# Attention head pipeline: the order of score, transpose, value product and background work in each trip

A Trainium2 kernel in Tile, reviewed for correctness before it was run.

## The reference

~~~python
import math
import jax, jax.numpy as jnp
from jax import lax
import numpy as np
D_MODEL = 1024
BATCH = 1
SEQ = 1024
DEPTH = 2
N_META = 16
N_MIXERS = 2
N_ATTN_LAYERS = (DEPTH + 1) // 2
N_GLA_LAYERS = DEPTH // 2
DA_HEADS = 8
DA_HEAD_DIM = D_MODEL // DA_HEADS // 2
DA_V_DIM = 2 * DA_HEAD_DIM
Q_BLOCK = 128
GLA_HEADS = 4
GLA_KEY_DIM = D_MODEL // 2
GLA_VAL_DIM = D_MODEL
GLA_HK = GLA_KEY_DIM // GLA_HEADS
GLA_HV = GLA_VAL_DIM // GLA_HEADS
GLA_GATE_RANK = 16
GLA_GATE_NORM = 16.0
GLA_CHUNK = 64
GLA_IN_DIM = 2 * GLA_KEY_DIM + 2 * GLA_VAL_DIM + GLA_GATE_RANK
D_FF = 4 * D_MODEL
EPS = 1e-6
kernel_name = "hybrid_diffattn_gla_sqrelu"
def rmsnorm(x, w):
    xf = x.astype(jnp.float32)
    y = xf * lax.rsqrt(jnp.mean(xf * xf, axis=-1, keepdims=True) + EPS)
    return (y * w.astype(jnp.float32)).astype(x.dtype)
def lambda_init_for(layer_idx):
    return 0.8 - 0.6 * math.exp(-0.3 * layer_idx)
def alibi_slopes(n_heads):
    return 2.0 ** (-8.0 * jnp.arange(1, n_heads + 1, dtype=jnp.float32) / n_heads)
def diff_attention(x, w_in, lam_params, subln_w, w_out, lambda_init):
    B, L, _ = x.shape
    q, k, v = jnp.split(x @ w_in, [D_MODEL, 2 * D_MODEL], axis=-1)
    q = q.reshape(B, L, DA_HEADS, 2, DA_HEAD_DIM)
    k = k.reshape(B, L, DA_HEADS, 2, DA_HEAD_DIM)
    v = v.reshape(B, L, DA_HEADS, DA_V_DIM)
    lp = lam_params.astype(jnp.float32)
    lam = jnp.exp(jnp.sum(lp[0] * lp[1])) - jnp.exp(jnp.sum(lp[2] * lp[3])) + lambda_init
    slopes = alibi_slopes(DA_HEADS)[None, :, None, None, None]
    scale = DA_HEAD_DIM ** -0.5
    bounds = [(0, N_META)] + [(s, min(s + Q_BLOCK, L)) for s in range(N_META, L, Q_BLOCK)]
    outs = []
    for s, e in bounds:
        qb = q[:, s:e]
        kb = k[:, :e]
        vb = v[:, :e]
        scores = jnp.einsum('bqhcd,bkhcd->bhcqk', qb, kb).astype(jnp.float32) * scale
        dist = (jnp.arange(s, e)[:, None] - jnp.arange(e)[None, :]).astype(jnp.float32)
        scores = jnp.where(dist >= 0.0, scores - slopes * dist, -jnp.inf)
        p = jax.nn.softmax(scores, axis=-1)
        attn = p[:, :, 0] - lam * p[:, :, 1]
        outs.append(jnp.einsum('bhqk,bkhe->bqhe', attn.astype(vb.dtype), vb))
    o = jnp.concatenate(outs, axis=1)
    o = rmsnorm(o, subln_w) * (1.0 - lambda_init)
    return o.reshape(B, L, DA_HEADS * DA_V_DIM) @ w_out
def gla_chunk(S, q, k, v, glog):
    C = q.shape[2]
    b = jnp.cumsum(glog, axis=2)
    causal = jnp.tril(jnp.ones((C, C), dtype=bool))
    diff = b[:, :, :, None, :] - b[:, :, None, :, :]
    decay = jnp.exp(jnp.where(causal[:, :, None], diff, -jnp.inf))
    a = jnp.einsum('bhid,bhjd,bhijd->bhij', q, k, decay)
    o = jnp.einsum('bhij,bhje->bhie', a, v) + jnp.einsum('bhid,bhde->bhie', q * jnp.exp(b), S)
    b_last = b[:, :, -1:, :]
    S = jnp.exp(b_last[:, :, 0, :, None]) * S + jnp.einsum('bhjd,bhje->bhde', k * jnp.exp(b_last - b), v)
    return S, o
def gla(x, w_in, w_gate_up, gate_bias, norm_w, w_out):
    B, L, _ = x.shape
    splits = [GLA_KEY_DIM, 2 * GLA_KEY_DIM, 2 * GLA_KEY_DIM + GLA_VAL_DIM, 2 * GLA_KEY_DIM + 2 * GLA_VAL_DIM]
    q, k, v, g, gz = jnp.split(x @ w_in, splits, axis=-1)
    glog = jax.nn.log_sigmoid((gz @ w_gate_up + gate_bias).astype(jnp.float32)) / GLA_GATE_NORM
    def heads(t, d):
        return t.reshape(B, L, GLA_HEADS, d).transpose(0, 2, 1, 3).astype(jnp.float32)
    q = heads(q, GLA_HK) * (GLA_HK ** -0.5)
    k = heads(k, GLA_HK)
    v = heads(v, GLA_HV)
    glog = heads(glog, GLA_HK)
    S0 = jnp.zeros((B, GLA_HEADS, GLA_HK, GLA_HV), jnp.float32)
    S, o_meta = gla_chunk(S0, q[:, :, :N_META], k[:, :, :N_META], v[:, :, :N_META], glog[:, :, :N_META])
    n_real = L - N_META
    n_chunks = n_real // GLA_CHUNK
    def to_chunks(t):
        t = t[:, :, N_META:]
        return t.reshape(B, GLA_HEADS, n_chunks, GLA_CHUNK, t.shape[-1]).transpose(2, 0, 1, 3, 4)
    def step(state, inp):
        return gla_chunk(state, *inp)
    _, o_real = lax.scan(step, S, (to_chunks(q), to_chunks(k), to_chunks(v), to_chunks(glog)))
    o_real = o_real.transpose(1, 2, 0, 3, 4).reshape(B, GLA_HEADS, n_real, GLA_HV)
    o = jnp.concatenate([o_meta, o_real], axis=2).transpose(0, 2, 1, 3)
    o = rmsnorm(o, norm_w) * jax.nn.silu(g.reshape(B, L, GLA_HEADS, GLA_HV).astype(jnp.float32))
    return o.reshape(B, L, GLA_VAL_DIM).astype(x.dtype) @ w_out
def sq_relu_mlp(x, w_up, w_down):
    return jnp.square(jax.nn.relu(x @ w_up)) @ w_down
def setup_inputs(seed: int = 0) -> dict:
    key = jax.random.key(seed)
    ks = jax.random.split(key, 17)
    def nrm(k, shape, scale):
        return jax.random.normal(k, shape, jnp.float32) * scale
    return {
        "x": nrm(ks[0], (BATCH, SEQ, D_MODEL), 1.0),
        "meta_tokens": nrm(ks[1], (N_META, D_MODEL), 1.0),
        "mix_norm_w": 1.0 + nrm(ks[2], (DEPTH, D_MODEL), 0.02),
        "attn_w_in": nrm(ks[3], (N_ATTN_LAYERS, D_MODEL, 3 * D_MODEL), D_MODEL ** -0.5),
        "attn_lambda": nrm(ks[4], (N_ATTN_LAYERS, 4, DA_HEAD_DIM), 0.1),
        "attn_subln_w": 1.0 + nrm(ks[5], (N_ATTN_LAYERS, DA_V_DIM), 0.02),
        "attn_w_out": nrm(ks[6], (N_ATTN_LAYERS, DA_HEADS * DA_V_DIM, D_MODEL), (DA_HEADS * DA_V_DIM) ** -0.5),
        "gla_w_in": nrm(ks[7], (N_GLA_LAYERS, D_MODEL, GLA_IN_DIM), D_MODEL ** -0.5),
        "gla_w_gate_up": nrm(ks[8], (N_GLA_LAYERS, GLA_GATE_RANK, GLA_KEY_DIM), GLA_GATE_RANK ** -0.5),
        "gla_gate_bias": nrm(ks[9], (N_GLA_LAYERS, GLA_KEY_DIM), 0.02),
        "gla_norm_w": 1.0 + nrm(ks[10], (N_GLA_LAYERS, GLA_HV), 0.02),
        "gla_w_out": nrm(ks[11], (N_GLA_LAYERS, GLA_VAL_DIM, D_MODEL), GLA_VAL_DIM ** -0.5),
        "mlp_norm_w": 1.0 + nrm(ks[12], (DEPTH, D_MODEL), 0.02),
        "mlp_w_up": nrm(ks[13], (DEPTH, D_MODEL, D_FF), D_MODEL ** -0.5),
        "mlp_w_down": nrm(ks[14], (DEPTH, D_FF, D_MODEL), D_FF ** -0.5),
        "final_norm_w": 1.0 + nrm(ks[15], (D_MODEL,), 0.02),
    }
def reference(x, meta_tokens, mix_norm_w, attn_w_in, attn_lambda, attn_subln_w, attn_w_out,
              gla_w_in, gla_w_gate_up, gla_gate_bias, gla_norm_w, gla_w_out,
              mlp_norm_w, mlp_w_up, mlp_w_down, final_norm_w):
    B = x.shape[0]
    meta = jnp.broadcast_to(meta_tokens[None].astype(x.dtype), (B, N_META, D_MODEL))
    h = jnp.concatenate([meta, x], axis=1)
    for i in range(DEPTH):
        hn = rmsnorm(h, mix_norm_w[i])
        j = i // N_MIXERS
        if i % N_MIXERS == 0:
            h = h + diff_attention(hn, attn_w_in[j], attn_lambda[j], attn_subln_w[j], attn_w_out[j],
                                   lambda_init_for(i))
        else:
            h = h + gla(hn, gla_w_in[j], gla_w_gate_up[j], gla_gate_bias[j], gla_norm_w[j], gla_w_out[j])
        h = h + sq_relu_mlp(rmsnorm(h, mlp_norm_w[i]), mlp_w_up[i], mlp_w_down[i])
    return rmsnorm(h[:, N_META:], final_norm_w)
_drawn_inputs = setup_inputs
def setup_inputs(seed=0):
    import zlib
    import numpy as np
    out = dict(_drawn_inputs(seed))
    spreads = {}
    factors = {'attn_lambda': 4.83,
     'attn_subln_w': 2.917,
     'gla_gate_bias': 8.0,
     'gla_norm_w': 25.826,
     'final_norm_w': 8.161,
     'mlp_norm_w': 3.04}
    for name, (base, spread) in spreads.items():
        noise = np.random.default_rng([zlib.crc32(name.encode()), seed]).standard_normal(out[name].shape)
        drawn = base * np.exp(spread * noise) if base else spread * noise
        out[name] = __import__('jax').numpy.asarray(drawn.astype(out[name].dtype))
    for name, factor in factors.items():
        out[name] = (out[name] * factor).astype(out[name].dtype)
    return out
~~~

## The kernel before

This version passed the check below.

Parts that the change does not touch are left out, as marked.

~~~python
import math
from contextlib import ExitStack
import concourse.bass as bass
import concourse.tile as tile
from concourse import mybir
from concourse._compat import with_exitstack
F32 = mybir.dt.float32
F32R = mybir.dt.float32r
I32 = mybir.dt.int32
U8 = mybir.dt.uint8
AF = mybir.ActivationFunctionType
ALU = mybir.AluOpType
AX = mybir.AxisListType
P = 128
D = 1024
KT = D // P
NMETA = 16
SEQ = 1024
L = SEQ + NMETA
NH = 8
GH = 4
EPS = 1e-6
LAM0 = 0.2
QUADS = (1, 4, 16)
CH3 = ((0, 348), (348, 346), (694, 346))
CH2 = ((16, 512), (528, 512))
SP_MIXW, SP_MLPW, SP_FINW, SP_SUBW, SP_GB, SP_GNW, SP_N = 0, 16, 32, 40, 41, 45, 47
# ... lines 28 to 33 left out
XB = tuple(range(22, 32)) + tuple(range(34, 40))
HB = (32, 33, 16, 17, 18, 19, 20, 21)
NP = 3
PAIRS = ((0, 3), (1, 4), (2, 5), (6, 7))
KPERM = (0, 1, 2, 6, 3, 4, 5, 7)
CT = ((0, 512), (512, 512))
CTAIL = ((0, 512), (512, 256), (768, 256))
@with_exitstack
def tile_hybrid_trunk(ctx, tc, hT, win, lamp, wout, gwin, gwz, gwup, gwout, wup, wdn, wdl,
# ... lines 43 to 48 left out
    cpool = ctx.enter_context(tc.tile_pool(name="cpool", bufs=1))
    spool = ctx.enter_context(tc.tile_pool(name="spool", bufs=1))
    wpool = ctx.enter_context(tc.tile_pool(name="wpool", bufs=2))
    tpool = ctx.enter_context(tc.tile_pool(name="tpool", bufs=4))
    mpool = ctx.enter_context(tc.tile_pool(name="mpool", bufs=2))
    dpool = ctx.enter_context(tc.tile_pool(name="dpool", bufs=1, space=bass.MemoryType.DRAM))
    ppool = ctx.enter_context(tc.tile_pool(name="ppool", bufs=1, space=bass.MemoryType.PSUM))
    def slot(i, name, dt=F32, shape=(P, L)):
        return spool.tile(list(shape), dt, tag=f"s{i}", name=nm(name))
    BANKS = {"pj": 2, "s": 3, "tp": 2, "o": 1}
    PS = ppool.tile([P, 8, 512], F32, name="PS")
# ... lines 60 to 65 left out
    ALLB = ["pj", "pj", "s", "s", "s", "tp", "tp", "o"]
# ... lines 67 to 74 left out
    def tmp(name):
        return tpool.tile([P, 520], F32, tag="tmp", name=nm(name))
    ident = cpool.tile([P, P], F32, name="ident")
    ones = cpool.tile([P, P], F32, name="ones")
    sm = cpool.tile([P, SP_N], F32, name="sm")
    nsd = cpool.tile([P, L], F32, tag="dist", name="nsd")
    one_b = cpool.tile([P, 1], F32, name="one_b")
    nc.scalar.preload_act_table_set("natural_log_exp_and_others")
    nc.vector.memset(one_b, 1.0)
    eps_b = cpool.tile([P, 1], F32, name="eps_b")
# ... lines 85 to 107 left out
    def w_dma(n):
        if n < len(units) and n not in raws:
# ... lines 110 to 114 left out
            raw = wpool.tile([P, KT * P], F32, tag="raw", name=nm("raw"))
            dst = raw[:, :w]
            if len(src.shape) == 3:
                dst = dst.rearrange("p (m c) -> p m c", m=src.shape[1])
            nc.sync.dma_start(dst, src)
            raws[n] = raw
    def w_split(n, alloc=None):
        if n >= len(units) or n in split:
            return
        w = units[n][1]
# ... lines 125 to 128 left out
        if alloc is None:
            wh = wpool.tile([P, KT * P], F32R, tag="wh", name=nm("wh"))
# ... lines 131 to 138 left out
            wl = wpool.tile([P, KT * P], F32R, tag="wl", name=nm("wl"))
# ... lines 140 to 153 left out
    def mm3(ps, w, wc, xs, c0, n, k0=0, k1=None):
        wh, wl = w
        k1 = len(xs) if k1 is None else k1
        for j in range(k0, k1):
            xh, xl = xs[j]
# ... lines 159 to 161 left out
            nc.tensor.matmul(ps[:, :n], wh[:, w0:w0 + P], xl[:, c0:c0 + n], start=False,
                             stop=j == len(xs) - 1)
    KCOLS = [k * P for k in range(KT)]
    def proj(xs, chunks, evict, bank, done=None, ahead=True, cuts=()):
        w = w_use(ahead)
        for c0, n in chunks:
# ... lines 168 to 174 left out
            evict(ps, c0, n)
            if c0 + n == L and done is not None:
                done()
            yield
    def proj_k(get_x, chunks, evicts, bank, mid=None):
        w = [w_use() for _ in evicts]
        pss = [[bank() for _ in chunks] for _ in evicts]
        for k in range(KT):
            x = get_x(k)
            for u in range(len(evicts)):
                for (c0, n), ps in zip(chunks, pss[u]):
                    for pi, (wi, xi) in enumerate(((0, 0), (1, 0), (0, 1))):
                        nc.tensor.matmul(ps[:, :n], w[u][wi][:, k * P:(k + 1) * P], x[xi][:, c0:c0 + n],
                                         start=k == 0 and pi == 0, stop=k == KT - 1 and pi == 2)
        if mid is not None:
            mid()
# ... lines 191 to 206 left out
    def new_acc():
        return cpool.tile([P, L], F32, tag="rs", name=nm("rs"))
# ... lines 209 to 230 left out
    def small_rs(ssq, add, cnt, lo, hi):
        w = mpool.tile([P, 16], F32, tag="nrm_w", name=nm("nw"))
        r = mpool.tile([P, 16], F32, tag="nrm_r", name=nm("nr"))
        t = mpool.tile([P, 16], F32, tag="nrm_t", name=nm("nt"))
# ... lines 235 to 249 left out
    for n in range(2):
        raws[n] = wpool.tile([P, KT * P], F32, tag="raw", name=nm("raw"))
        early.append((wpool.tile([P, KT * P], F32R, tag="wh", name=nm("wh")),
                      wpool.tile([P, KT * P], F32R, tag="wl", name=nm("wl"))))
# ... lines 254 to 275 left out
    for m in range(KT):
# ... lines 277 to 280 left out
        elif m == 2:
            early_split(0, 256, W7)
            early_split(1, 256, W7)
        xs.append(make_x(hs[m], SP_MIXW + m, 2 * m, 2 * m + 1))
    acc = rs = new_acc()
    osp = [dpool.tile([P, 2, L], F32, tag=f"osp{h}", name=f"osp{h}") for h in range(NH)]
    LO, HI = slice(0, 64), slice(64, 128)
    subw = cpool.tile([P, 1], F32, name="subw")
    nlam = cpool.tile([P, 1], F32, name="nlam")
# ... lines 290 to 297 left out
    def split_q(h, q):
        b = 16 + 8 * (h % 2)
        Q = [slot(b + c, "Q", F32R) for c in range(2)]
# ... lines 301 to 305 left out
    def split_k(h, k):
        b = 16 + 8 * (h % 2)
        KH = [slot(b + 2 + c, "KH", F32R) for c in range(2)]
        KL = [slot(b + 4 + c, "KL", F32R) for c in range(2)]
# ... lines 310 to 315 left out
    def turn_v(h, v):
        V = slot(16 + 8 * (h % 2) + 6, "V", F32, (P, 8, P))
        Vm = mpool.tile([P, P], F32, tag="vm", name=nm("vm"))
# ... lines 319 to 341 left out
    class Head:
        def __init__(self, h, R):
            self.h, self.R = h, R
            self.sums = mpool.tile([P, 2, 9], F32, tag="sums", name=nm("sums"))
            self.ssq = mpool.tile([P, 9], F32, tag="ssq", name=nm("ssq"))
            self.e, self.pt, self.osb = {}, {}, {}
        def score(self, i):
            if i == 0 and self.h > 0:
                nc.scalar.mul(nsd, nsd, 0.5)
            Q, (KH, KL), sums = self.R["Q"], self.R["K"], self.sums
# ... lines 352 to 355 left out
            st4 = mpool.tile([P, 16], F32, tag="mx", name=nm("mx"))
# ... lines 357 to 359 left out
            for c in range(2):
                for j, (c0, n) in enumerate(chs):
# ... lines 362 to 364 left out
                    nc.tensor.matmul(ps[:, :w], Q[c][:, q0:q0 + P], KL[c][:, c0:c0 + w], start=False, stop=True)
                    last = j == len(chs) - 1
                    nc.vector.tensor_tensor_reduce(
                        e[c][:, c0:c0 + n], ps[:, :n], nsd[:, off + c0:off + c0 + n], 1.0,
# ... lines 369 to 379 left out
            self.e[i] = e[0]
        def turn(self, i):
            a = self.e.pop(i)
            blocks = [(NMETA + P * b, b) for b in range(i)] + [(0, -1)]
            res = []
            for g in range(0, len(blocks), 4):
                part = blocks[g:g + 4]
                tp = psum("tp")
                pt = tmp("pt")
                w = P * len(part)
                if i == 0:
                    nc.tensor.transpose(tp[:NMETA, :P], a[:, 0:NMETA], ident)
# ... lines 392 to 397 left out
            self.pt[i] = res
        def av(self, i):
            V, Vm = self.R["V"]
            res = self.pt.pop(i)
            o = psum("o")
            n = len(res)
            for d, (pt, j, b) in enumerate(res):
                s = slice(j * P, (j + 1) * P)
# ... lines 406 to 419 left out
        def norm(self, lo, hi):
# ... lines 421 to 424 left out
            idx = list(range(lo, hi))
            while idx:
                part, idx = idx[:4], idx[4:]
                tp = psum("tp")
# ... lines 429 to 444 left out
    def first_ev(ev):
        return lambda ps, c0, n: late.append((ev, ps, c0, n))
    late = []
    for m in range(KT):
# ... lines 449 to 466 left out
    lq = mpool.tile([P, 4], F32, tag="lam", name="lq", bufs=1)
# ... lines 468 to 470 left out
                                       lp[:, 128 * j + 64:128 * j + 128], ALU.mult, ALU.mult,
                                       accum_out=lq[:, j:j + 1])
    nc.scalar.activation(lq[:, 0:2], lq[:, 0:2], AF.Exp)
    nc.vector.tensor_sub(lq[:, 2:3], lq[:, 1:2], lq[:, 0:1])
    nc.vector.tensor_scalar(nlam, lq[:, 2:3], LAM0, None, ALU.subtract)
    nc.vector.tensor_scalar(subw, sm[:, SP_SUBW:SP_SUBW + 1], 1.0 - LAM0, None, ALU.mult)
    def reload(src, j, base, n=L):
        oh = slot(base[2 * j], "oh", F32R, (P, n))
        ol = slot(base[2 * j + 1], "ol", F32R, (P, n))
        nc.sync.dma_start(oh.bitcast(F32), src[:, 0, :])
        nc.sync.dma_start(ol.bitcast(F32), src[:, 1, :])
        return oh, ol
    class Cfg:
        def __init__(self, os, hsl, ops, tw):
            self.os, self.hsl, self.ops, self.tw = os, hsl, ops, tw
            self.subs = [(0, 260), (260, 260)] if tw == 520 else [(0, 512)]
            self.chunks = CH3 if tw == 520 else CT
            self.C = os[7:11]
            self.wop = list(os[11:16]) + list(hsl[2:4])
            self.raw = hsl[0:2]
            self.ring = (ops[0:16], os)
            self.acc = list(ops[16:20]) + list(hsl)
        def place(self, p):
            if p == 3:
                return list(self.os[:7])
            o = self.ops
            return [o[p], o[3 + 2 * p], o[4 + 2 * p], o[9 + 2 * p], o[10 + 2 * p]] + (
                [o[15 + 2 * p], o[16 + 2 * p]] if p < 2 else [o[19], "dist"])
    cfg0 = Cfg(tuple(range(16)), (32, 33, 16, 17), XB + (18, 19, 20, 21), 520)
    cfg1 = Cfg((8, 9, 10, 11) + XB[:12], (1, 2, 12, 13), (0, 3, 4, 5, 6, 7, 14, 15) + HB + XB[12:], 512)
    cfgs = (cfg0, cfg1)
    def op_slot(i, name):
        if i == "dist":
            return cpool.tile([P, L], F32R, tag="dist", name=nm(name))
        return slot(i, name, F32R)
    def build_pair(cfg, p, xa, xb):
        tw = cfg.tw
        S0, Ha, La, Hb, Lb, H1, L1 = [op_slot(i, "xop") for i in cfg.place(p)]
        t0, t1, al = slice(0, tw), slice(tw, 2 * tw), slice(0, 2 * tw)
        T1, T2, T3, T4 = [tmp("T")[:, :tw] for _ in range(4)]
        nc.vector.tensor_sub(T1, xa[:, t1], xa[:, t0])
        split_to(S0[:, t0], S0[:, t1], xa[:, t0])
        nc.vector.tensor_sub(T2, xb[:, t1], T1)
        split_to(Ha[:, t1], La[:, t1], T2)
        nc.vector.tensor_sub(T3, xb[:, t1], xa[:, t1])
        split_to(Hb[:, t0], Lb[:, t0], T3)
        nc.vector.tensor_sub(T4, xb[:, t0], T2)
        split_to(H1[:, al], L1[:, al], xb[:, al])
        split_to(Hb[:, t1], Lb[:, t1], T4)
        split_to(Ha[:, t0], La[:, t0], T1)
        return {"B11": (S0[:, t0], S0[:, t1]), "T1": (Ha[:, t0], La[:, t0]), "T2": (Ha[:, t1], La[:, t1]),
                "T3": (Hb[:, t0], Lb[:, t0]), "T4": (Hb[:, t1], Lb[:, t1]),
                "B21": (H1[:, t0], L1[:, t0]), "B22": (H1[:, t1], L1[:, t1])}
    class OutProj:
        def __init__(self, cfg, osrc, on, hsrc, hm, wcol, kpart):
            self.__dict__.update(locals())
            self.os, self.hs, self.xw, self.X = {}, {}, {}, [None] * 4
            self.sq = None
            self.chunks = cfg.chunks
            self.s = slice(0, 2 * cfg.tw)
        def load_o(self, j):
            self.os[j] = reload(self.osrc[j], j, self.cfg.os, self.on)
        def new_o(self, j):
            self.os[j] = (slot(self.cfg.os[2 * j], "oh", F32R, (P, self.on)),
                          slot(self.cfg.os[2 * j + 1], "ol", F32R, (P, self.on)))
        def put_o(self, j, t, c0, n):
            oh, ol = self.os[j]
            nc.scalar.copy(oh[:, c0:c0 + n], t[:, :n])
            nc.vector.tensor_sub(ol[:, c0:c0 + n], t[:, :n], oh[:, c0:c0 + n].bitcast(F32))
        def load_h(self, m):
            a, b, c, d = self.cfg.hsl
            h = slot((a, b, c, d, a, d, b, a)[m], "h")
            nc.sync.dma_start(h[:, self.s], self.hsrc[m])
            self.hs[m] = h
        def run(self, m, w, wc, ks, bank):
            h = self.hs[m]
            if m >= 6:
                self.xw[m] = slot(self.cfg.C[m - 4], "xw")
            for c0, n in self.chunks:
                ps = bank()
                mm3(ps, w, wc, [self.os[k] for k in ks], c0, n)
                nc.vector.tensor_add(h[:, c0:c0 + n], ps[:, :n], h[:, c0:c0 + n])
                if m >= 6:
                    nc.scalar.activation(self.xw[m][:, c0:c0 + n], h[:, c0:c0 + n], AF.Copy, scale=self.wc(m))
                yield
        def wc(self, m):
            return sm[:, self.wcol + m:self.wcol + m + 1]
        def partial(self):
            for m in range(NP):
                self.load_h(m)
                w = w_use()
                yield from self.run(m, w, KCOLS, range(self.kpart), bank_pj)
        def squares(self, m):
            tw = self.cfg.tw
            if self.sq is None:
                self.sq = new_acc()
            feed(self.sq, m == 0, self.hs[m], [(0, tw), (tw, tw)])
        def finish_m(self, m):
            h = self.hs[m]
            nc.sync.dma_start(self.hm[m], h[:, self.s])
            if m < KT - 1:
                self.squares(m)
            if m < 6:
                nc.scalar.activation(h[:, self.s], h[:, self.s], AF.Copy, scale=self.wc(m))
                self.xw[m] = h
            for p, (a, b) in enumerate(PAIRS):
                if m == b:
                    self.X[p] = build_pair(self.cfg, p, self.xw[a], self.xw[b])
        def rest(self, hook):
            wB = w_use(ahead=False)
            nk = KT - self.kpart
            for m in (0, 3, 1, 4, 2, 5, 6, 7):
                if m < NP:
                    drain(self.run(m, wB, [(m * nk + q) * P for q in range(nk)], range(self.kpart, KT), bank_any))
                else:
                    self.load_h(m)
                    drain(self.run(m, w_use(), KCOLS, range(KT), bank_any))
                if m == KT - 1:
                    hook()
                self.finish_m(m)
            self.squares(KT - 1)
    def up_raw(layer, p):
        cfg = cfgs[layer]
        r = []
        for e in range(2):
            if p % 2 == 0:
                t = wpool.tile([P, KT * P], F32, tag="raw", name=nm("raw"))
            else:
                t = slot(cfg.raw[e], "raw", F32, (P, KT * P))
            nc.sync.dma_start(t, wup[layer, 2 * p + e])
            r.append(t)
        return r
    hm0 = [dpool.tile([P, L], F32, tag=f"hm0{m}", name=f"hm0{m}") for m in range(KT)]
    hm1 = [dpool.tile([P, SEQ], F32, tag=f"hm1{m}", name=f"hm1{m}") for m in range(KT)]
    op0 = OutProj(cfg0, osp, L, [hT[m * P:(m + 1) * P, :] for m in range(KT)], hm0, SP_MLPW, 7)
    def tail0():
        for j in range(7):
            op0.load_o(j)
            yield
    R = R0
    prev = []
    for h in range(NH):
        hd = Head(h, R)
        R = {}
        fill = att_project(h + 1, R) if h + 1 < NH else tail0()
        for i in range(9):
            prev.append((hd, i))
            sc = hd.score(i)
            for step in "FSFSTFA":
                if step == "T" and len(prev) > 2:
                    prev[0][0].turn(prev[0][1])
                elif step == "S":
                    next(sc, None)
                elif step == "F":
                    next(fill, None)
                elif step == "A" and len(prev) > 2:
                    o, j = prev.pop(0)
                    o.av(j)
    while prev:
        o, j = prev.pop(0)
        o.turn(j)
        o.av(j)
    drain(fill)
    drain(op0.partial())
    DORD = (5, 1, 6, 7, 3, 4, 2)
    INTO = {5: (1, 1), 3: (0, 1), 1: (0, 0), 6: (0, 1), 7: (1, 1), 4: (1, 0), 2: (0, 0)}
    WSRC = {5: ("A21", "A22"), 1: ("A11",), 6: (), 7: ("A22",), 3: ("A12",), 4: ("A22",), 2: ("A12",)}
    QUART = ("A11", "A12", "A21", "A22")
    NP2 = 16
    class Down:
        def __init__(self, layer, op, cfg, xd, hook):
            self.__dict__.update(locals())
            self.tw, self.ns = cfg.tw, len(cfg.subs)
            self.half = (slice(0, cfg.tw), slice(cfg.tw, 2 * cfg.tw))
            self.acc, self.S, self.W, self.X, self.R, self.st = {}, {}, {}, {}, {}, {}
            self.nr = self.nw = self.nx = self.nd = 0
            self.rawp, self.wp, self.stage, self.nsum, self.adds = [], 1, {}, 0, []
            if self.ns == 2:
                self.more = {6, 7}
                self.kept = {5: ((1, 1), (0, 1)), 7: ((1, 1), (1, 0))}
            else:
                self.more = {6, 7, 3, 4}
                self.kept = {5: ((1, 1),)}
            steps = [(i, kp) for i in DORD for kp in range(NP2)]
            self.xseq = steps
            self.wseq = steps[:96] + ([(2, mp, q) for mp in range(4) for q in range(4)] if self.ns == 2
                                      else steps[96:])
            self.rseq = []
            for i in DORD[:6]:
                self.rseq += [(i, h, a) for h in range(8) for a in WSRC[i]]
            self.rseq += [(2, h, "A12") for h in range(8)]
            self.xring = list(cfg.os[11:14]) + [cfg.os[15]] + list(cfg.os[7:11]) + list(cfg.os[:7]) + [cfg.os[14]]
        def bank(self, i, mp):
            if self.ns == 2:
                return (0, 4, 2, 6)[mp]
            return ((0, 2, 6, 7), (1, 3, 4, 5))[i in (1, 6, 7, 4)][mp]
        def raw_place(self, n):
            if n in (2, 3):
                return self.cfg.hsl[n - 2]
            return None if self.rseq[n][0] in (4, 2) or n % 4 < 2 else self.cfg.ops[8 + n % 2]
        def raw(self, upto, done=None):
            while self.nr < min(upto, len(self.rseq)):
                n = self.nr
                i, h, a = self.rseq[n]
                at = self.raw_place(n)
                if at is None and done is not None and len(self.rawp) >= 2 and self.rawp[-2] >= done:
                    return
                if at is None:
                    self.rawp.append(n)
                    t = wpool.tile([P, KT * P], F32, tag="raw", name=nm("raw"))
                else:
                    t = slot(at, "raw", F32, (P, KT * P))
                if i == 2 and self.ns == 2:
                    nc.sync.dma_start(t, wdl[h])
                else:
                    nc.sync.dma_start(t, wdn[self.layer, QUART.index(a), h])
                self.R[i, h, a] = t
                self.nr += 1
        def raw_of(self, i, j, a):
            return self.R[i, j // 2, a][:, 512 * (j % 2):512 * (j % 2) + 512]
        def w_place(self, n):
            o = self.cfg.ops
            if n >= 96 and self.ns == 1:
                k = n - 96
                if k < 8:
                    return o[k]
                if k < 12:
                    return o[2 + k]
            if n in (2, 3):
                return self.cfg.hsl[n]
            if n < 80 and n % 8 >= 4:
                return o[6 + n % 8]
            return None
        def sum_w(self, upto):
            while self.nsum < min(upto, 80):
                n = self.nsum
                i, j = self.wseq[n]
                if n > self.nw and i in (5, 7, 3) and self.rneed(n) > self.nr:
                    return
                if i in (5, 7, 3):
                    self.raw(self.rneed(n))
                if i == 5:
                    if j % 2 == 0:
                        self.S[j // 2] = slot(self.cfg.ops[j // 2], "S", F32, (P, 2, 512))
                    nc.vector.tensor_add(self.S[j // 2][:, j % 2, :], self.raw_of(5, j, "A21"),
                                         self.raw_of(5, j, "A22"))
                elif i in (7, 3):
                    src = self.raw_of(i, j, WSRC[i][0])
                    nc.vector.tensor_sub(src, src, self.S[j // 2][:, j % 2, :])
                self.nsum += 1
        def make_w(self, upto):
            while self.nw < min(upto, len(self.wseq)):
                n = self.nw
                it = self.wseq[n]
                i = it[0]
                j = it[1] if len(it) == 2 else 4 * it[1] + it[2]
                nr = self.rneed(n)
                self.raw(nr)
                at = self.w_place(n)
                if at is None:
                    self.wp = 1 - self.wp
                    o = wpool.tile([P, KT * P], F32R, tag=("wh", "wl")[self.wp], name=nm("wop"))
                else:
                    o = slot(at, "wop", F32R, (P, KT * P))
                self.sum_w(n + 2)
                if i in (5, 6):
                    src = self.S[j // 2][:, j % 2, :]
                else:
                    src = self.raw_of(i, j, WSRC[i][0])
                split_to(o[:, :512], o[:, 512:], src)
                if i == 1:
                    S = self.S[j // 2][:, j % 2, :]
                    nc.vector.tensor_sub(S, S, src)
                self.W[it] = o
                self.nw += 1
                if j % 2 == 1:
                    self.raw(nr - len(WSRC[i]) + 4, nr - len(WSRC[i]))
        def rneed(self, n):
            i = DORD[n // 16]
            c = sum(8 * len(WSRC[q]) for q in DORD[:n // 16])
            return c + len(WSRC[i]) * ((n % 16) // 2 + 1)
        def dma_x(self, upto):
            while self.nd < min(upto, 112):
                i, kp = self.xseq[self.nd]
                n = self.nd
                if n < 4:
                    at, v = self.cfg.os[14], n % 2
                else:
                    at, v = self.cfg.ops[14 + n // 2 % 2], n % 2
                if at not in self.stage:
                    self.stage[at] = slot(at, "xr", F32, (P, 2, self.tw))
                t = self.stage[at][:, v, :]
                nc.sync.dma_start(t, self.xd[i][kp])
                self.X[i, kp] = t
                self.nd += 1
        def make_x(self, upto):
            tw = self.tw
            while self.nx < min(upto, 112):
                i, kp = self.xseq[self.nx]
                self.dma_x(self.nx + 1)
# ... lines 771 to 784 left out
        def mul(self, i, kp, mp, subs, banks, more):
            W = self.W[(i, kp)] if (i, kp) in self.W else self.W[i, mp, kp // 4]
            wc = (mp if (i, kp) in self.W else kp % 4) * P
            X, tw = self.X[i, kp], self.tw
            for q, (wo, xo) in enumerate(((0, 0), (512, 0), (0, tw))):
                for (c0, n), b in zip(subs, banks):
                    nc.tensor.matmul(PS[:, b, :n], W[:, wo + wc:wo + wc + P], X[:, xo + c0:xo + c0 + n],
                                     start=kp == 0 and q == 0 and not more, stop=kp == NP2 - 1 and q == 2,
                                     skip_group_check=more)
        def part(self, e, mp, h, c0=0, n=None):
# ... lines 795 to 805 left out
        def add_kept(self):
            t, e, mp, h = self.adds.pop(0)
            a = self.part(e, mp, h)
            nc.vector.tensor_add(a, a, t)
# ... lines 810 to 813 left out
        def run(self):
            ns, subs = self.ns, self.cfg.subs
            t = 0
            for i in DORD[:6]:
                for kp in range(NP2):
                    for mp in range(4):
                        b = self.bank(i, mp)
                        self.mul(i, kp, mp, subs, range(b, b + ns), i in self.more)
                        if kp == NP2 - 1:
                            self.evict(i, mp, 0, b, ns, subs[0][1])
                    if i == 1 and kp < 8:
                        self.load_acc((kp // 2) + 4 * (kp % 2), 1)
                    elif i == 1 and kp < 12:
                        self.load_acc(kp - 4, 0)
                    elif i == 6 and kp < 4:
                        self.load_acc(kp, 0)
                    if self.adds and i in (1, 3) and kp >= (6 if i == 1 else 2):
                        self.add_kept()
                    self.hook(self, i, kp)
# ... lines 833 to 847 left out
            else:
                for s in range(2):
                    sub = [(256 * s, 256)]
                    for j in range(64):
                        kp, mp = (j // 4, j % 4) if s == 0 else (j % 16, j // 16)
                        if s == 0 and mp == 0:
                            self.make_w(96 + kp + 8)
                            self.make_x(96 + kp + 8)
# ... lines 856 to 860 left out
    PROD = {1: ("A11", "B11"), 2: ("A12", "B21"), 3: ("S4", "B22"), 4: ("A22", "T4"), 5: ("S1", "T1"),
# ... lines 862 to 872 left out
    def mlp(layer, op, cfg, hook):
        tw, subs = cfg.tw, cfg.subs
        xd = {i: [dpool.tile([P, tw], F32, tag=f"xd{i}_{p}", name=nm("xd")) for p in range(NP2)] for i in DORD}
        dn = Down(layer, op, cfg, xd, hook)
        ns = len(subs)
        raw, wops, S = {}, {}, {}
        ring = [0]
# ... lines 880 to 907 left out
        def wop_next():
            if made[0] == len(make):
                return
            i, p = make[made[0]]
            made[0] += 1
            kind, t = places[ring[0] % len(places)]
            ring[0] += 1
            if kind == "w":
                o = wpool.tile([P, KT * P], F32R, tag=t, name=nm("wop"))
# ... lines 917 to 919 left out
            if i == 1:
                sums(p, "S1")
            elif i == 2 and p != 1 and p + 1 < NP2:
                get_raw(p + 1)
            name = PROD[i][0]
# ... lines 925 to 936 left out
            elif (i, p) == (3, 0):
                get_raw(2)
            elif i == (7 if p > 1 else 4) and 0 < p < NP2 - 1:
                sums(p + 1, "S1")
        def part(ps, o, x, c0, n, kp, start, stop, more):
            xh, xl = x
            for q, (wi, xi) in enumerate(((0, xh), (512, xh), (0, xl))):
                nc.tensor.matmul(ps[:, :n], o[:, wi + kp * P:wi + (kp + 1) * P], xi[:, c0:c0 + n],
                                 start=start and q == 0, stop=stop and q == 2, skip_group_check=more)
        def early():
            first.append(used[0])
            for _ in range(3):
                wop_next()
        op.rest(early)
        X = op.X
# ... lines 952 to 957 left out
        def product(i, p, k0=0, k1=4):
            o, b = wops[i, p], bank_of(i, p)
            for si, (c0, n) in enumerate(subs):
                for kp in range(k0, k1):
                    part(PS[:, b + si, :], o, X[kp][PROD[i][1]], c0, n, kp, kp == 0 and i in (1, 2, 5),
                         kp == 3, i not in (1, 2, 5))
        C = {}
# ... lines 965 to 967 left out
        def gate(p, e, half, src=None):
            c = flat(C[p][e][:, half])
            nc.vector.scalar_tensor_tensor(c, c if src is None else src, 0.0, flat(rs2[:, half]), ALU.max, ALU.mult)
            h = C[p][e][:, half]
            due.append((t + 1, lambda: nc.scalar.activation(h, h, AF.Square)))
        def spill_pair(p):
            C0, C1 = C.pop(p)
            sub = nc.vector.tensor_sub
            T1, T2, T3, T4 = [tmp("T")[:, :tw] for _ in range(4)]
# ... lines 977 to 987 left out
        def after(i, p):
# ... lines 989 to 997 left out
            elif i == 7:
                nc.scalar.copy(flat(C1[:, g]), ps)
                add(flat(C1[:, g]), banks(bank_of(5, p), ns, subs[0][1]), flat(C1[:, g]))
                pend.append((p, 1, g))
            elif i == 2:
                add(flat(C0[:, f]), ps, flat(C0[:, f]))
                pend.append((p, 0, f))
            elif i == 4:
                gate(p, 1, f, ps)
# ... lines 1007 to 1009 left out
            if rs_done[0]:
                while pend:
                    gate(*pend.pop(0))
            if i == 3:
                due.append((t + 2, lambda: spill_pair(p)))
            settle(t)
        due = []
# ... lines 1017 to 1023 left out
        def rs_bank():
            return PS[:, next(free), :]
        for _ in range(len(lead) - 3):
            wop_next()
        for kp in range(4):
# ... lines 1029 to 1035 left out
        ahead = 7
        t = len(lead)
        for x in seq:
            if isinstance(x, str):
# ... lines 1040 to 1054 left out
    hsp = [dpool.tile([P, SEQ], F32, tag=f"hsp{m}", name=f"hsp{m}") for m in range(KT)]
# ... lines 1056 to 1070 left out
    def hook0(dn, i, k):
        if i == 4 and k % 2 == 1 and k < 14:
            to_x(dn, k // 2, 1)
        elif i == 2:
# ... lines 1075 to 1089 left out
    gsp = [dpool.tile([P, 2, SEQ], F32, tag=f"gsp{m}", name=f"gsp{m}") for m in range(KT)]
    gm = cpool.tile([P, L], F32, tag="dist", name="gla_misc")
    masks = slot(12, "masks", U8, (P, len(QUADS), 192))
    for li in range(len(QUADS)):
        mraw = tpool.tile([P, 192], I32, tag="tmp", name=nm("mraw"))
        nc.sync.dma_start(mraw, masks_d[:, li, :])
        nc.vector.tensor_copy(masks[:, li, :], mraw)
    REAL = slice(NMETA, L)
    gz = slot(0, "gz", F32R)
    nc.gpsimd.memset(gz.bitcast(F32), 0.0)
    ZA, ZB, ZC = slice(0, 16), slice(32, 48), slice(64, 80)
# ... lines 1101 to 1116 left out
    def gla_qk(hd, R):
# ... lines 1118 to 1125 left out
        wg = mpool.tile([16, P], F32, tag="wg", name=nm("wg"), bufs=1)
# ... lines 1127 to 1151 left out
    def gla_vg(hd, R):
        V = [slot(3 + e, "gV", F32, (P, 4, 256)) for e in range(2)]
        Vm = mpool.tile([NMETA, 256], F32, tag="vm", name=nm("gvm"))
        G = []
        R.update(V=V, Vm=Vm, G=G)
        def turn(v, e):
            for g in range(2):
                tp = psum("tp")
# ... lines 1160 to 1167 left out
        for e in range(2):
            v = slot(13 + e, "gv")
            yield from proj(xs, CH3, ev_rs(v), bank_pj, lambda: turn(v, e), cuts=(4,))
        def gate(g, e):
            t = slot(13 + e, "gt")
# ... lines 1173 to 1179 left out
        for e in range(2):
            g = slot(5 + e, "gg")
            G.append(g)
            yield from proj(xs, CH2, ev_rs(g), bank_pj, lambda: gate(g, e), cuts=(4,))
    def gla_scores(hd, R):
        q, k = R["q"], R["k"]
        T = {1: R["T1"]}
        A = slot(HB[4], "A", F32, (P, 8, P))
# ... lines 1188 to 1203 left out
        for li, s in enumerate(QUADS):
            W = 4 * s
# ... lines 1206 to 1211 left out
            for h in range(2):
# ... lines 1213 to 1220 left out
                for j in range(2):
                    ps = psum("s" if len(pss) < 3 else "o")
                    for c in range(2):
                        c0 = NMETA + P * (4 * h + 2 * j + c)
                        x0 = 96 * (2 * j + c)
                        nc.tensor.matmul(ps[:, 192 * c:192 * c + 192], k[:, c0:c0 + P], m3[:, :, x0:x0 + 96],
                                         start=True, stop=True)
                    pss.append(ps)
                mul(qh[:, :, 1, :], qh[:, :, 1, :], Th[:, :, 0, :].to_broadcast([P, nh, s]))
                mul(qh[:, :, 2:4, :], vb[:, :, 0:3:2, :], Th[:, :, 0:1, :].to_broadcast([P, nh, 2, s]))
# ... lines 1231 to 1276 left out
    def gla_out(hd, R):
        q, V, Vm, G, A, khT, khTm, dec = (R[n] for n in ("q", "V", "Vm", "G", "A", "khT", "khTm", "dec"))
        Sv = gm[:, 0:768].rearrange("p (r e) -> p r e", e=256)
        ssq = mpool.tile([P, 9], F32, tag="ssq", name=nm("gssq"))
# ... lines 1281 to 1288 left out
        for c in range(8):
# ... lines 1290 to 1302 left out
            if c % 4 == 3:
# ... lines 1304 to 1310 left out
                for e in range(2):
# ... lines 1312 to 1316 left out
                    nc.vector.scalar_tensor_tensor(ot[:, :512], tp, sm[:, SP_GNW + e:SP_GNW + e + 1],
                                                   G[e][:, t0:t0 + 512], ALU.mult, ALU.mult)
                    ots.append(ot)
                for e, ot in enumerate(ots):
                    if kept:
# ... lines 1322 to 1330 left out
    def along(core, fill):
        more = True
        while more:
            more = next(core, True) is None
            next(fill, None)
        drain(fill)
    R = {}
    drain(gla_qk(0, R))
    for hd in range(GH):
# ... lines 1340 to 1342 left out
        R = R2
    drain(op1.partial())
    fin = [None]
    def sq1(dn, m, c0, n):
        if fin[0] is None:
            fin[0] = cpool.tile([P, L], F32, tag="dist", name="fin_acc")
# ... lines 1349 to 1356 left out
    def hook1(dn, i, k):
# ... lines 1358 to 1364 left out
        elif i == 2:
            if k < 32 and k % 8 == 4:
                sq1(dn, k // 8, 0, 512)
            elif 32 <= k < 60 and k % 8 == 2:
                out1(dn, k // 8, 512, 512)
            elif 60 <= k < 64:
                sq1(dn, k - 56, 0, 256)
            elif k == 71:
                fin1(0, 256, 0)
            elif k >= 64 and (k + 1) % 16 == 0:
                sq1(dn, 4 + (k - 64) // 16, 256, 256)
            elif 82 <= k < 114 and k % 4 == 2:
                out1(dn, (k - 82) // 4, 0, 256)
            if k == 127:
# ... lines 1379 to 1382 left out
def _layout(inputs):
# ... lines 1384 to 1404 left out
    dist = (-0.5 * np.where(dd >= 0, dd, 1e30)).astype(np.float32)
    masks = np.zeros((P, len(QUADS), 2, 96), np.int32)
    key = np.arange(P)[:, None]
    col = np.arange(96)[None, :]
# ... lines 1409 to 1413 left out
    return {
# ... lines 1415 to 1430 left out
        "dist": dist,
        "masks": masks.reshape(P, len(QUADS), 192),
    }
def kernel(**inputs):
# ... lines 1435 to 1442 left out
    for name, a in laid.items():
        arrays[f"in_{name}_dram"] = a
        args.append(nc.dram_tensor(f"in_{name}_dram", a.shape, _mybir.dt.from_np(a.dtype), kind="ExternalInput").ap())
    args.append(nc.dram_tensor("out_0_dram", (D, SEQ), _mybir.dt.float32, kind="ExternalOutput").ap())
# ... lines 1447 to 1452 left out
~~~

## The change

The attention loop interleaves scoring, background projection work (`fill`), transposing the probability block (`turn`) and multiplying it by V (`av`). The change moves the transpose to the end of a trip and runs the value product one trip later, from a new `turned` list. The tensor engine then no longer waits for the PSUM evacuation of a transpose it has just issued. The loops after the main loop finish the one block already turned and the two not yet turned.

~~~diff
--- before.py
+++ after.py
@@ -607,28 +607,30 @@
         for j in range(7):
             op0.load_o(j)
             yield
     R = R0
-    prev = []
+    prev, turned = [], []
     for h in range(NH):
         hd = Head(h, R)
         R = {}
         fill = att_project(h + 1, R) if h + 1 < NH else tail0()
         for i in range(9):
             prev.append((hd, i))
             sc = hd.score(i)
-            for step in "FSFSTFA":
+            for step in "FSFSFAT":
                 if step == "T" and len(prev) > 2:
-                    prev[0][0].turn(prev[0][1])
+                    turned.append(prev.pop(0))
+                    turned[-1][0].turn(turned[-1][1])
                 elif step == "S":
                     next(sc, None)
                 elif step == "F":
                     next(fill, None)
-                elif step == "A" and len(prev) > 2:
-                    o, j = prev.pop(0)
+                elif step == "A" and turned:
+                    o, j = turned.pop(0)
                     o.av(j)
-    while prev:
-        o, j = prev.pop(0)
+    for o, j in turned:
+        o.av(j)
+    for o, j in prev:
         o.turn(j)
         o.av(j)
     drain(fill)
     drain(op0.partial())
~~~

## The check

The check is the build for the chip, then a run in the instruction-level simulator with its race detector on. The run must end, and the outputs must be finite and agree with the reference within bounds. The ways it can end:

A. it passes
B. a data race: two accesses to the same memory (SBUF, PSUM or DRAM) that nothing orders, a PSUM bank conflict among them
C. a semaphore race: a wait that different increments can meet, or an increment or clear that is not ordered with a wait and can change what the wait sees
D. deadlock or hang: instructions wait on each other for ever, whether the build finds the cycle, the simulator stops, or the run times out
E. NaN or inf turns up in an output or on the way
F. wrong values: finite, but they differ from the reference by more than the check allows
G. a read of memory that was never written or still holds another tile's data, or an access out of bounds
H. the build refuses the kernel: no space, an operand or instruction that the hardware rules do not allow, or a check of the builder such as low-precision accumulation
I. the chip stops the program with an error

## The review, before the run

**List accounting.** Each trip appends one block to `prev`. From the third trip on, T moves one block to `turned`, and from the fourth trip on A takes one out. After trip (7,8), `turned` holds (7,6) and `prev` holds (7,7) and (7,8). The closing loops run `av(6)`, then `turn` and `av` for 7 and 8. No block is lost or repeated, and the order of `av` is unchanged.

**Probability tiles `e`.** `turn(n-2)` still runs in trip n after both score steps. The lifetime is the same as before.

**`pt` tiles.** The tag `tmp` has four slots. Block 8 has nine pieces, so `turn` makes three `pt` tiles. A now precedes T within a trip, so the old tiles are consumed before new ones are written. They do live across the next trip's F and S steps. A `tmp` user there may have to wait for a slot, but the shown `av` matmuls need only `pt`, V and the `o` bank. They can be scheduled ahead, so no cycle is visible.

**PSUM.** `psum("o")` and `psum("tp")` are views of one tile `PS`, whose accesses are ordered by dependency tracking. Moving the calls moves those dependencies with them.

**V, `sums`, `ssq`.** V is in slot `16 + 8 * (h % 2) + 6`, which head h+2 reuses. The last `av` of head h now falls in trip (h+1,2), and the tile release covers the later reader. `sums` and `ssq` have two buffers, and head h's are finished before head h+2 starts.

**`nsd`.** Only the shown score code reads it, and score order does not change.

**`osp` and `tail0`.** This is the place that deserves the least trust. During head 7 the fill is `tail0()`, which runs `op0.load_o(j)` and yields, for j from 0 to 6. `load_o` calls `reload(self.osrc[j], ...)`, which reads all of `osp[j]` by DMA, both planes and all L columns.

Both step strings contain three F steps. In head 7, trip 0 loads heads 0 to 2, trip 1 loads heads 3 to 5, and the first F of trip 2 loads head 6.

`osp[6]` is complete only after `av` of (6,8), because its last 128 columns, 912 to 1039, come from that block. The call to `norm` is hidden. However, the main loop calls only `score`, `turn` and `av`, so the store must follow from `av`.

- Before: trip (7,0) ran `av` of (6,7). Trip (7,1) ran `turn` and `av` of (6,8). The load of head 6 at the start of (7,2) came just after, with no F to spare.
- After: trip (7,0) runs `av` of (6,6) and turns (6,7). Trip (7,1) runs `av` of (6,7) and turns (6,8). Trip (7,2) starts with F, which issues `load_o(6)`; `av` of (6,8) follows only at its A step.

So the load of `osp[6]` is now traced before the last store into it. Tile derives its edges from program order: the late store waits for the load as a write after a read. Nothing makes the load wait for the store. This is an ordered access in the wrong direction, so the race detector has nothing to report.

Heads 0 to 5 are safe because their last `av` falls in trip 2 of the next head, long before head 7. Head 7 goes through `put_o` or a later path and is not read by `tail0`.

**What is seen.** `osp` tiles have one tag each, so no earlier tile's bytes lie there. The unwritten columns of `osp[6]` are NaN in the simulator. They land in slots 12 and 13, and `op0.partial()` multiplies them with k below 7. `mm3` spreads them to every output feature of those tokens, then to `h` and the rest of the trunk.

If `norm` stores nothing before block 8, the load reads a tile that has had no write at all. That could surface as a refused read or a build failure. The `lo, hi` arguments suggest several calls per head, so a partly written tile is more likely.

Chances: A 4%, B 2%, C 1%, D 5%, E 57%, F 5%, G 22%, H 3%, I 1%.

Forecast: E.

## The result

The version produced NaN or inf.

~~~text
NonfiniteError: osp6_162 has 81920 nan elements, 61.53846153846154%
~~~

## The repair

A later version passed the same check. Against the failing version:

~~~diff
--- before.py
+++ after.py
@@ -598,18 +598,20 @@
             else:
                 t = slot(cfg.raw[e], "raw", F32, (P, KT * P))
             nc.sync.dma_start(t, wup[layer, 2 * p + e])
             r.append(t)
         return r
     hm0 = [dpool.tile([P, L], F32, tag=f"hm0{m}", name=f"hm0{m}") for m in range(KT)]
     hm1 = [dpool.tile([P, SEQ], F32, tag=f"hm1{m}", name=f"hm1{m}") for m in range(KT)]
     op0 = OutProj(cfg0, osp, L, [hT[m * P:(m + 1) * P, :] for m in range(KT)], hm0, SP_MLPW, 7)
     def tail0():
+        for _ in range(3):
+            yield
         for j in range(7):
             op0.load_o(j)
             yield
     R = R0
     prev, turned = [], []
     for h in range(NH):
         hd = Head(h, R)
         R = {}
         fill = att_project(h + 1, R) if h + 1 < NH else tail0()
~~~

## Why

**The fault.** The change moves each `av` that the main loop ran one trip later, but the background generator `tail0()` keeps its old pace. For head 7 that generator is the fill, and it loads `osp[0]` to `osp[6]` back from DRAM:

`for j in range(7):` / `op0.load_o(j)` / `yield`

`load_o` calls `reload`, whose first transfer is `nc.sync.dma_start(oh.bitcast(F32), src[:, 0, :])`. That reads all 1040 columns of one plane.

**The count.** Both step strings, "FSFSTFA" and "FSFSFAT", hold three F steps. In head 7, trip 0 loads heads 0 to 2, trip 1 loads heads 3 to 5, and the first F of trip 2 loads head 6.

- Before: trip 0 of head 7 ran `av` of (6,7), and trip 1 ran `av` of (6,8). The load of head 6 came right after, at the start of trip 2.
- After: when head 7 begins, `turned` holds (6,6), and `prev` holds (6,7) and (6,8). The A steps of trips 0, 1 and 2 run `av` of (6,6), (6,7) and (6,8). In "FSFSFAT", F comes first and A sixth, so in trip 2 the load is traced before `av` of (6,8).

The scheduler builds its dependencies from the order in which the code issues the accesses. The early load therefore waits for no later store. The store is ordered after the load as a write after a read, which leaves the race detector nothing to report.

**The message.** One plane is 128 × 1040 = 133120 elements, and 81920 of 133120 is 61.538 %, the figure printed. So the message counts a read of one plane, not the whole tile of two. 81920 / 128 is 640 columns, five blocks of 128. The other 400 are 16 + 3 × 128: the meta block and three full blocks.

The shape fits stores made in groups through `def norm(self, lo, hi):`, with blocks 0 to 3 stored earlier and blocks 4 to 8 stored only after the last `av`. `osp6` is the one tile of head 6, and the simulator fills memory that was never written with NaN. The check stopped at this source tile. Nothing printed shows NaN reaching a matmul.

**The repair.** It adds `for _ in range(3):` / `yield` at the head of `tail0`, and nothing else. Three F steps are one trip. The F steps of trip 0 now do nothing, those of trip 1 load heads 0 to 2, those of trip 2 load heads 3 to 5, and the first F of trip 3 loads head 6. `av` of (6,8) is the A step of trip 2, so the store is traced first and the load waits for it as a read after a write.

This is a cure, not a silencing: the same bytes are read after they are written. It is still an arrangement by count. The load follows the last store by no F step, exactly as in the version before the change, so another trip of delay would break it again. A `tail0` that issues each load only once that head's last store into `osp` has been traced would not depend on the count (not run).

The new step string and the `turned` list stand unchanged in the version that passed. The turn, the value product and the closing loops are therefore not at fault in themselves.

**Not settled.** The exact lines that store into `osp` are left out. The split at block 4 is read from the count, and which plane was read is not named.

## On a chip

Yes: by the code's own order, the load of `osp[6]` would run before its last stores, and five blocks of head 6 would enter the output projection as whatever bytes DRAM held. Those need not be NaN, so the result could be finite and wrong with no error raised; this rests on the code and the printed count, and no chip run is shown.

## The review in hindsight

The review named the cause and the letter. The deciding step was to count F steps against A steps across the head boundary: "Trip (7,2) starts with F, which issues `load_o(6)`; `av` of (6,8) follows only at its A step." It also saw that the old order had "no F to spare", and that the resulting order is a legal write after read which the race detector cannot flag.

Its estimate of the missing part was a lower bound. It spoke of "its last 128 columns, 912 to 1039", while the run found 640 columns unwritten. The `lo, hi` arguments of `norm`, which the review itself cited, already hinted that several blocks are stored at once.

It followed the NaN through `mm3` to the trunk, but the check stopped earlier, at `osp6` itself. The 22 % on G was a fair hedge, because the event is a read of bytes never written; the tool reported it by its NaN content.

## What to carry to other kernels

When a pipeline stage is moved one trip later, list every consumer that runs on its own counter, such as a generator advanced a fixed number of times per trip, and recount its first access against the new last write. Do the count at the boundary between outer loop passes, where the last items of one pass finish inside the next. Automatic dependencies follow the order in which accesses are traced: a load traced before its store is ordered and free of races, yet reads whatever the memory held before that store.
